# A change to a kernel

A Trainium2 kernel in Tile for eight cores. Each change is traced through the code before it is run; then its result is given, and at the end why.

## The inputs

From the reference program:

~~~python
D_MODEL = 2048
BATCH = 1
SEQ = 512
DEPTH = 1
CHUNK = 64
N_MIXERS = 2
N_RWKV = (DEPTH + N_MIXERS - 1) // N_MIXERS
N_MAMBA = DEPTH // N_MIXERS
RWKV_HEAD = 64
RWKV_HEADS = D_MODEL // RWKV_HEAD
LORA_DECAY = 96
LORA_ICLR = 96
LORA_VALUE = 64
LORA_GATE = 256
GN_EPS = 64e-5
SSM_INNER = 2 * D_MODEL
SSM_HEAD = 64
SSM_HEADS = SSM_INNER // SSM_HEAD
SSM_GROUPS = 8
SSM_HPG = SSM_HEADS // SSM_GROUPS
SSM_STATE = 128
SSM_CONV = 4
SSM_BC = SSM_GROUPS * SSM_STATE
SSM_CONV_DIM = SSM_INNER + 2 * SSM_BC
SSM_PROJ = SSM_INNER + SSM_CONV_DIM + SSM_HEADS
FFN_HIDDEN = 5504
FFN_CONV = 3
RMS_EPS = 1e-6
N_MOD = 6
kernel_name = "rwkv7_mamba2_convffn_sandwich_adaln_trunk"
~~~

The reference program's inputs, by name, type and shape, before any split over the cores:

~~~text
x: bfloat16 [1, 512, 2048]
c: bfloat16 [1, 2048]
ada_w: bfloat16 [2048, 12288]
ada_b: bfloat16 [12288]
ada_table: bfloat16 [1, 12288]
norm_mix_pre: bfloat16 [1, 2048]
norm_mix_post: bfloat16 [1, 2048]
norm_ffn_pre: bfloat16 [1, 2048]
norm_ffn_post: bfloat16 [1, 2048]
rwkv_mu: bfloat16 [1, 6, 2048]
rwkv_w_rkv: bfloat16 [1, 3, 2048, 2048]
rwkv_w0: bfloat16 [1, 2048]
rwkv_w1: bfloat16 [1, 2048, 96]
rwkv_w2: bfloat16 [1, 96, 2048]
rwkv_a0: bfloat16 [1, 2048]
rwkv_a1: bfloat16 [1, 2048, 96]
rwkv_a2: bfloat16 [1, 96, 2048]
rwkv_v0: bfloat16 [0, 2048]
rwkv_v1: bfloat16 [0, 2048, 64]
rwkv_v2: bfloat16 [0, 64, 2048]
rwkv_g1: bfloat16 [1, 2048, 256]
rwkv_g2: bfloat16 [1, 256, 2048]
rwkv_k_k: bfloat16 [1, 2048]
rwkv_k_a: bfloat16 [1, 2048]
rwkv_r_k: bfloat16 [1, 32, 64]
rwkv_ln_w: bfloat16 [1, 2048]
rwkv_ln_b: bfloat16 [1, 2048]
rwkv_w_o: bfloat16 [1, 2048, 2048]
ssm_w_in: bfloat16 [0, 2048, 10304]
ssm_conv_w: bfloat16 [0, 4, 6144]
ssm_conv_b: bfloat16 [0, 6144]
ssm_dt_bias: bfloat16 [0, 64]
ssm_a_log: bfloat16 [0, 64]
ssm_d: bfloat16 [0, 64]
ssm_norm: bfloat16 [0, 4096]
ssm_w_out: bfloat16 [0, 4096, 2048]
ffn_w_in: bfloat16 [1, 2048, 11008]
ffn_conv_w: bfloat16 [1, 3, 11008]
ffn_conv_b: bfloat16 [1, 11008]
ffn_w_out: bfloat16 [1, 5504, 2048]
~~~

## The kernel

This version passes the check below.

~~~python
from contextlib import ExitStack
import ml_dtypes
import numpy as np
import concourse.bass as bass
from concourse import mybir
F = mybir.dt.float32
BF = mybir.dt.bfloat16
A = mybir.AluOpType
ACT = mybir.ActivationFunctionType
GROUPS = [list(range(8))]
ALL = ("core_a", "core_b", "hbm")
D = 2048
T = 512
EXPM05 = 0.6065306597126334
PSUM = bass.MemoryType.PSUM
def input_shard_spec():
    c2 = (None, ALL)
    return {
        "norm_mix_pre": c2,
        "norm_mix_post": c2,
        "norm_ffn_pre": c2,
        "norm_ffn_post": c2,
        "rwkv_w_rkv": (None, None, None, ALL),
        "rwkv_w0": c2,
        "rwkv_w1": (None, None, ALL),
        "rwkv_w2": (None, None, ALL),
        "rwkv_a0": c2,
        "rwkv_a1": (None, None, ALL),
        "rwkv_a2": (None, None, ALL),
        "rwkv_g2": (None, None, ALL),
        "rwkv_k_k": c2,
        "rwkv_k_a": c2,
        "rwkv_r_k": (None, ALL, None),
        "rwkv_ln_w": c2,
        "rwkv_ln_b": c2,
        "rwkv_w_o": (None, ALL, None),
        "ffn_w_out": (None, ALL, None),
    }
def _consts():
    bf = ml_dtypes.bfloat16
    p = np.arange(128)
    ident = np.eye(128, dtype=np.float32)
    same = (p[:, None] // 32) == (p[None, :] // 32)
    strict = (same & (p[None, :] > p[:, None])).astype(np.float32)
    incl = (same & (p[None, :] >= p[:, None])).astype(np.float32)
    bd32 = same.astype(np.float32)
    ones_bd = ((p[:, None] // 64) == (p[None, :] // 64)).astype(np.float32)
    id64 = np.concatenate([np.eye(64), np.eye(64)], 0).astype(np.float32)
    cb = np.concatenate([ident, strict, incl, incl, ones_bd, ones_bd / 64.0, id64, ident - ones_bd / 64.0, strict.T], 1).astype(bf)
    i = p % 32
    j = np.arange(32)
    low = (i[:, None] > j[None, :]).astype(np.float32)
    up = (i[:, None] < j[None, :]).astype(np.float32)
    id32 = (i[:, None] == j[None, :]).astype(np.float32)
    cf = np.concatenate([low, up, id32, bd32, (p[:, None] // 8 == p[None, :] // 8) / float(D)], 1).astype(np.float32)
    sel = (p[None, :] % 8 == np.arange(8)[:, None]).astype(np.float32)
    return cb, cf, sel.astype(bf)
def kernel(tc, ins, outs):
    nc = tc.nc
    V, S, G, PE = nc.vector, nc.scalar, nc.gpsimd, nc.tensor
    out = outs[0]
    rid = nc.sync.partition_id()
    cb_np, cf_np, sel_np = _consts()
    cb_d = nc.inline_tensor(cb_np, name="cst_b")
    cf_d = nc.inline_tensor(cf_np, name="cst_f")
    sel_d = nc.inline_tensor(sel_np, name="cst_s")
    root = ExitStack()
    def pool(name, bufs=1, space=None, stack=root, side="left"):
        if space is None:
            return stack.enter_context(tc.tile_pool(name=name, bufs=bufs, side=side))
        return stack.enter_context(tc.tile_pool(name=name, bufs=bufs, space=space))
    with root:
        cp = pool("cst")
        cb = cp.tile([128, cb_np.shape[1]], BF, name="cb")
        cf = cp.tile([128, cf_np.shape[1]], F, name="cf")
        ident = cb[:, 0:128]
        m_k = cb[:, 128:512]
        ones_bd = cb[:, 512:640]
        mean_bd = cb[:, 640:768]
        id64 = cb[:, 768:832]
        cent_bd = cb[:, 832:960]
        low_bd = cb[:, 960:1088]
        up_bd = cb[:, 128:256]
        low, up, id32 = cf[:, 0:32], cf[:, 32:64], cf[:, 64:96]
        bd32 = cf[:, 96:224]
        pairm = cf[:, 224:352]
        seg = cp.tile([128, T], F, name="seg")
        G.memset(seg[:], 1.0)
        G.memset(seg[:, 0::32], 0.0)
        sel = cp.tile([8, 128], BF, name="sel")
        xr = cp.tile([128, 4, 256], BF, name="xr")
        frow = cp.tile([48, 128], BF, name="frow")
        st2 = cp.tile([128, 32], F, name="st2")
        crow = cp.tile([16, 128], BF, name="crow")
        nc.sync.dma_start(out=crow[:], in_=ins["c"].rearrange("o (k p) -> (o k) p", p=128))
        b20 = cp.tile([128, 3], F, name="b20")
        G.memset(b20[:, 0:1], 6.931471805599453)
        G.memset(b20[:, 1:2], 64e-5)
        G.memset(b20[:, 2:3], 1e-6)
        th = cp.tile([16, 128], F, name="th")
        S.activation(th[:], crow[:], ACT.Tanh, scale=0.5)
        ph = ExitStack()
        px = ExitStack()
        pps = ExitStack()
        pp = pool("prep", stack=pps)
        hp_ = pool("ph", stack=ph)
        xp = pool("px", stack=px, side="right")
        xs = [xp.tile([128, D], BF, name=f"x{tb}") for tb in range(4)]
        csl = xp.tile([16, 128], BF, name="csl")
        adab = xp.tile([1, 2, 256], BF, name="adab")
        adat = xp.tile([1, 2, 256], BF, name="adat")
        nrow = xp.tile([1, 256], BF, name="nrow")
        badd = xp.tile([1, 2, 256], F, name="badd")
        mrow = xp.tile([1, 2, 256], F, name="mrow")
        srow = xp.tile([1, 2, 256], F, name="srow")
        grow = xp.tile([8, 512], F, name="grow")
        st = xp.tile([128, 8], F, name="st")
        ada1 = xp.tile([128, 16, 2, 256], BF, name="ada1")
        ada_v = ins["ada_w"].rearrange("(k p) (j r c) -> r p k j c", p=128, j=6, r=8)
        bt = ins["ada_b"].rearrange("(j r c) -> r j c", j=6, r=8)
        tt_ = ins["ada_table"].rearrange("o (j r c) -> r o j c", j=6, r=8)
        nc.sync.dma_start(out=adab[:], in_=bt[bass.ds(rid, 1), 0:2, :])
        nc.sync.dma_start(out=adat[:], in_=tt_[bass.ds(rid, 1), :, 0:2, :].squeeze(0))
        nc.scalar.dma_start(out=cb[:], in_=cb_d[:])
        for q in range(4):
            for j in range(2):
                nc.sync.dma_start(
                    out=ada1[:, 4 * q : 4 * q + 4, j, :],
                    in_=ada_v[bass.ds(rid, 1), :, 4 * q : 4 * q + 4, j, :].squeeze(0),
                )
        nc.scalar.dma_start(out=nrow[:], in_=ins["norm_mix_pre"][:, :])
        for tb in range(4):
            nc.sync.dma_start(out=xs[tb][:], in_=ins["x"][0, tb * 128 : (tb + 1) * 128, :])
        vrow = cp.tile([128, 128], BF, name="vrow")
        G.memset(vrow[:], 0.0)
        nc.scalar.dma_start(out=vrow[0:96, :], in_=ins["rwkv_mu"].rearrange("o m (k p) -> (o m k) p", p=128))
        nc.scalar.dma_start(out=cf[:], in_=cf_d[:])
        lw = hp_.tile([128, 16, 96], BF, name="lw")
        lwm = hp_.tile([128, 16, 96], BF, name="lwm")
        G.memset(lw[:], 0.0)
        G.memset(lwm[:], 0.0)
        hT = hp_.tile([128, 16, 520], BF, name="hT")
        xx = hp_.tile([128, 16, T], BF, name="xx")
        G.memset(hT[:, :, 0:8], 0.0)
        nc.scalar.dma_start(out=lw[:, :, 0:12], in_=ins["rwkv_w1"][0].rearrange("(k p) n -> p k n", p=128))
        nc.scalar.dma_start(out=lw[:, :, 32:44], in_=ins["rwkv_a1"][0].rearrange("(k p) n -> p k n", p=128))
        g1v = ins["rwkv_g1"][0].rearrange("(k p) (h r i) -> r p k h i", p=128, h=2, r=8)
        for h in range(2):
            nc.sync.dma_start(out=lw[:, :, 64 + 16 * h : 80 + 16 * h], in_=g1v[bass.ds(rid, 1), :, :, h, :].squeeze(0))
        for i, n in enumerate(["rwkv_w0", "rwkv_a0", "rwkv_k_k", "rwkv_k_a", "rwkv_ln_w", "rwkv_ln_b"]):
            nc.scalar.dma_start(out=vrow[96 + 2 * i : 98 + 2 * i, :], in_=ins[n].rearrange("o (k p) -> (o k) p", p=128))
        nc.scalar.dma_start(out=vrow[108:110, :], in_=ins["rwkv_r_k"].rearrange("o (k h) c -> (o k) (h c)", k=2))
        w_rkv = hp_.tile([128, 3, 16, 256], BF, name="w_rkv")
        wv = ins["rwkv_w_rkv"][0].rearrange("j (k p) n -> j p k n", p=128)
        w2 = hp_.tile([96, 256], BF, name="w2")
        a2 = hp_.tile([96, 256], BF, name="a2")
        g2 = hp_.tile([128, 2, 256], BF, name="g2")
        for j in (1, 0, 2):
            for q in range(2):
                nc.sync.dma_start(out=w_rkv[:, j, 8 * q : 8 * q + 8, :], in_=wv[j, :, 8 * q : 8 * q + 8, :])
            if j == 1:
                nc.sync.dma_start(out=w2[:], in_=ins["rwkv_w2"][0])
                nc.sync.dma_start(out=a2[:], in_=ins["rwkv_a2"][0])
                nc.sync.dma_start(out=g2[:], in_=ins["rwkv_g2"][0].rearrange("(h p) n -> p h n", p=128))
        pb = ExitStack()
        ps_l = pool("ps_l", bufs=2, space=PSUM, stack=pb)
        pa = ExitStack()
        ps_a = pool("ps_a", space=PSUM, stack=pa)
        ps_t = pool("ps_t", bufs=2, space=PSUM, stack=pa)
        V.scalar_tensor_tensor(th[:], th[:], 1.0, crow[:], op0=A.add, op1=A.mult)
        V.tensor_scalar(csl[:], th[:], 0.5, None, op0=A.mult)
        pst = ps_a.tile([128, 256], BF, name="pst")
        PE.transpose(pst[:, 0:16], csl[:], ident[0:16, 0:16])
        cT = cp.tile([128, 16], BF, name="cT")
        V.tensor_copy(cT[:], pst[:, 0:16])
        pst2 = ps_a.tile([128, 256], BF, name="pst2")
        vT = cp.tile([128, 128], F, name="vT")
        PE.transpose(pst2[:, 0:96], vrow[0:96, :], ident[0:96, 0:96])
        V.tensor_copy(vT[:, 0:96], pst2[:, 0:96])
        muT = vT[:, 0:96].rearrange("p (m k) -> p m k", m=6)
        for off, m, w in ((0, 3, 12), (32, 4, 12), (64, 5, 32)):
            V.tensor_tensor(lwm[:, :, off : off + w], lw[:, :, off : off + w], muT[:, m, :].unsqueeze(2).broadcast_to([128, 16, w]), op=A.mult)
        g1ps = ps_a.tile([1, 512], F, name="g1ps")
        for k in range(16):
            PE.matmul(g1ps[:], lhsT=cT[:, k : k + 1], rhs=ada1[:, k, :, :].rearrange("p j c -> p (j c)"), start=(k == 0), stop=(k == 15))
        V.tensor_tensor(badd[:], adab[:], adat[:], op=A.add)
        V.tensor_tensor(mrow[:], g1ps[:].rearrange("p (j c) -> p j c", j=2), badd[:], op=A.add)
        V.scalar_tensor_tensor(srow[:, 0, :], mrow[:, 1, :], 1.0, nrow[:], op0=A.add, op1=A.mult)
        V.tensor_copy(srow[:, 1, :], mrow[:, 0, :])
        with tc.collective(replica_groups=GROUPS, shared_outs=[grow[:]], sems=1) as cc:
            inc = cc.remote_dma_broadcast_einops(
                grow[:], srow[:].rearrange("p j c -> p (j c)"), remote_sem=cc.sems[0], repeat="R p f -> S (R p) f")
            cc.wait_inc(cc.sems[0], inc, acquire=[grow[:]])
        for tb in range(4):
            jk = xx[:, 4 * tb : 4 * tb + 4, :].rearrange("p a b -> p (a b)")
            if tb % 2 == 0:
                S.activation(jk, xs[tb][:], ACT.Square, accum_out=st[:, tb : tb + 1])
            else:
                V.scalar_tensor_tensor(jk, xs[tb][:], 1.0, xs[tb][:], op0=A.mult, op1=A.mult, accum_out=st[:, tb : tb + 1])
            S.activation(st[:, 4 + tb : 5 + tb], st[:, tb : tb + 1], ACT.Sqrt, scale=1.0 / D, bias=b20[:, 2:3])
            V.reciprocal(st[:, 4 + tb : 5 + tb], st[:, 4 + tb : 5 + tb])
            V.tensor_scalar(xs[tb][:], xs[tb][:], st[:, 4 + tb : 5 + tb], None, op0=A.mult)
        gps = ps_a.tile([128, 2, 2, 8], F, name="pst")
        for j in range(2):
            for h in range(2):
                o = j * 256 + h * 128
                PE.transpose(gps[:, j, h, :], grow[:, o : o + 128], id32[0:8, 0:8])
        g1T = cp.tile([128, 2, 16], F, name="g1T")
        V.tensor_copy(g1T[:].rearrange("p j (r h) -> p j h r", h=2), gps[:])
        plo = ps_l.tile([96, T], F, name="pl")
        lsd = hp_.tile([96, T], BF, name="lsd")
        def lora1(k):
            PE.matmul(plo[:], lhsT=lw[:, k, :], rhs=hT[:, k, 8:520], start=(k == 0), stop=False)
            PE.matmul(plo[:], lhsT=lwm[:, k, :], rhs=xx[:, k, :], start=False, stop=(k == 15))
        for k in range(16):
            pt = ps_t.tile([128, T], BF, name="pt")
            for tb in range(4):
                PE.transpose(pt[:, tb * 128 : (tb + 1) * 128], xs[tb][:, k * 128 : (k + 1) * 128], ident)
            if k % 4:
                S.activation(hT[:, k, 8:520], pt[:], ACT.Identity, scale=g1T[:, 0, k : k + 1], bias=g1T[:, 1, k : k + 1])
            else:
                V.tensor_scalar(hT[:, k, 8:520], pt[:], g1T[:, 0, k : k + 1], g1T[:, 1, k : k + 1], op0=A.mult, op1=A.add)
            V.tensor_tensor(xx[:, k, :], hT[:, k, 7:519], hT[:, k, 8:520], op=A.subtract)
            if k > 1:
                lora1(k - 2)
        PE.transpose(pst2[:, 128:142], vrow[96:110, :], ident[96:110, 96:110])
        V.tensor_copy(vT[:, 96:110], pst2[:, 128:142])
        w0T, a0T, kkT, kaT, lnw, lnb, rkT = (vT[:, 96 + 2 * i : 98 + 2 * i] for i in range(7))
        hw0 = cp.tile([128, 2], F, name="hw0")
        V.tensor_scalar(hw0[:], w0T, 0.5, None, op0=A.mult)
        ha0 = cp.tile([128, 2], F, name="ha0")
        V.tensor_scalar(ha0[:], a0T, 0.5, None, op0=A.mult)
        omka = cp.tile([128, 2], F, name="omka")
        V.tensor_scalar(omka[:], kaT, -1.0, 1.0, op0=A.mult, op1=A.add)
        nka = cp.tile([128, 2], F, name="nka")
        V.tensor_scalar(nka[:], kaT, -1.0, None, op0=A.mult)
        pa.close()
        lora1(14)
        lora1(15)
        S.activation(lsd[0:12, :], plo[0:12, :], ACT.Tanh)
        V.tensor_copy(lsd[32:44, :], plo[32:44, :])
        S.activation(lsd[64:96, :], plo[64:96, :], ACT.Tanh, scale=0.5)
        V.tensor_scalar(lsd[64:96, :], lsd[64:96, :], 0.5, 0.5, op0=A.mult, op1=A.add)
        lgw = hp_.tile([96, T], BF, name="lgw")
        lga = hp_.tile([96, T], BF, name="lga")
        lgg = hp_.tile([128, 2, T], BF, name="lgg")
        with tc.collective(replica_groups=GROUPS, shared_outs=[lgw[:], lga[:], lgg[:]], sems=3) as cc:
            inc = cc.remote_dma_broadcast_einops(lgw[:], lsd[0:12, :], remote_sem=cc.sems[0], repeat="R i t -> S (R i) t")
            cc.wait_inc(cc.sems[0], inc, acquire=[lgw[:]])
            inc = cc.remote_dma_broadcast_einops(lga[:], lsd[32:44, :], remote_sem=cc.sems[1], repeat="R i t -> S (R i) t")
            cc.wait_inc(cc.sems[1], inc, acquire=[lga[:]])
            inc = cc.remote_dma_broadcast_einops(lgg[:], lsd[64:96, :], remote_sem=cc.sems[2], repeat="R (h i) t -> S (R i) h t", sizes={"h": 2})
            cc.wait_inc(cc.sems[2], inc, acquire=[lgg[:]])
        ld = pp.tile([128, 2, T], F, name="ld", tag="ld")
        aT = pp.tile([128, 2, T], BF, name="aT")
        gT = pp.tile([128, 2, T], BF, name="gT")
        rT = pp.tile([128, 2, T], BF, name="rT")
        kT = pp.tile([128, 2, T], BF, name="kT")
        vvT = pp.tile([128, 2, T], BF, name="vvT")
        mp = pool("mix", bufs=8, stack=ph)
        ps_r = pool("ps_r", bufs=2, space=PSUM, stack=pb)
        def project(j, dst):
            pr_ = [ps_r.tile([128, T], F, name=f"prk{c}") for c in range(2)]
            for k in range(16):
                t1 = mp.tile([128, T], BF, name="t1")
                if k % 2 == 0:
                    V.tensor_scalar(t1[:], xx[:, k, :], muT[:, j, k : k + 1], None, op0=A.mult)
                else:
                    S.activation(t1[:], xx[:, k, :], ACT.Copy, scale=muT[:, j, k : k + 1])
                V.tensor_tensor(t1[:], t1[:], hT[:, k, 8:520], op=A.add)
                for c in range(2):
                    PE.matmul(pr_[c][:], lhsT=w_rkv[:, j, k, c * 128 : (c + 1) * 128], rhs=t1[:], start=(k == 0), stop=(k == 15))
            for c in range(2):
                S.activation(dst[:, c, :], pr_[c][:], ACT.Copy)
        project(1, kT)
        for c in range(2):
            cs_ = slice(c * 128, (c + 1) * 128)
            pz = ps_l.tile([128, T], F, name="pl")
            PE.matmul(pz[:], lhsT=w2[:, cs_], rhs=lgw[:], start=True, stop=True)
            S.activation(ld[:, c, :], pz[:], ACT.Tanh, scale=0.5, bias=hw0[:, c : c + 1])
            pz = ps_l.tile([128, T], F, name="pl")
            PE.matmul(pz[:], lhsT=a2[:, cs_], rhs=lga[:], start=True, stop=True)
            S.activation(aT[:, c, :], pz[:], ACT.Tanh, scale=0.5, bias=ha0[:, c : c + 1])
            pz = ps_l.tile([128, T], F, name="pl")
            PE.matmul(pz[:], lhsT=g2[:, 0, cs_], rhs=lgg[:, 0, :], start=True, stop=False)
            PE.matmul(pz[:], lhsT=g2[:, 1, cs_], rhs=lgg[:, 1, :], start=False, stop=True)
            S.activation(gT[:, c, :], pz[:], ACT.Copy)
        V.tensor_scalar(ld[:], ld[:], 1.0, -0.5 * EXPM05, op0=A.add, op1=A.mult)
        V.tensor_scalar(aT[:], aT[:], -0.5, -0.5, op0=A.mult, op1=A.add)
        project(0, rT)
        project(2, vvT)
        pb.close()
        px.close()
        ph.close()
        late = ExitStack()
        lp = pool("late", stack=late, side="right")
        a2p = pool("ada2", bufs=8, stack=late, side="right")
        adab2 = lp.tile([1, 4, 256], BF, name="adab2")
        adat2 = lp.tile([1, 4, 256], BF, name="adat2")
        nrow2 = lp.tile([1, 3, 256], BF, name="nrow2")
        badd2 = lp.tile([1, 4, 256], F, name="badd2")
        srow2 = lp.tile([1, 4, 256], F, name="srow2")
        nc.sync.dma_start(out=adab2[:], in_=bt[bass.ds(rid, 1), 2:6, :])
        nc.sync.dma_start(out=adat2[:], in_=tt_[bass.ds(rid, 1), :, 2:6, :].squeeze(0))
        for i, n in enumerate(["norm_mix_post", "norm_ffn_pre", "norm_ffn_post"]):
            nc.sync.dma_start(out=nrow2[:, i, :], in_=ins[n][:, :])
        grow2 = cp.tile([8, 1024], F, name="grow2")
        gst = {}
        def late_gemv(i):
            if i > 3:
                return
            hf, kh_ = i // 2, i % 2
            if kh_ == 0:
                gst["ps"] = ps2.tile([1, 512], F, name="g2ps")
            for q in range(4 * kh_, 4 * kh_ + 4):
                at = a2p.tile([128, 2, 2, 256], BF, name="at")
                for j in range(2):
                    nc.sync.dma_start(out=at[:, :, j, :], in_=ada_v[bass.ds(rid, 1), :, 2 * q : 2 * q + 2, 2 + 2 * hf + j, :].squeeze(0))
                for k in range(2):
                    PE.matmul(
                        gst["ps"][:], lhsT=cT[:, 2 * q + k : 2 * q + k + 1], rhs=at[:, k, :, :].rearrange("p j c -> p (j c)"),
                        start=(q == 0 and k == 0), stop=(q == 7 and k == 1))
            if kh_ == 1:
                sl = slice(2 * hf, 2 * hf + 2)
                G.tensor_tensor(badd2[:, sl, :], adab2[:, sl, :], adat2[:, sl, :], op=A.add)
                V.tensor_tensor(badd2[:, sl, :], gst["ps"][:].rearrange("p (j c) -> p j c", j=2), badd2[:, sl, :], op=A.add)
        def late_post():
            G.tensor_tensor(srow2[:, 0, :], badd2[:, 0, :], nrow2[:, 0, :], op=A.mult)
            G.tensor_copy(srow2[:, 1, :], badd2[:, 1, :])
            G.tensor_tensor(srow2[:, 2, :], badd2[:, 2, :], nrow2[:, 1, :], op=A.mult)
            G.tensor_tensor(srow2[:, 2, :], srow2[:, 2, :], nrow2[:, 1, :], op=A.add)
            G.tensor_tensor(srow2[:, 3, :], badd2[:, 3, :], nrow2[:, 2, :], op=A.mult)
            with tc.collective(replica_groups=GROUPS, shared_outs=[grow2[:]], sems=1) as cc:
                inc = cc.remote_dma_broadcast_einops(
                    grow2[:], srow2[:].rearrange("p j c -> p (j c)"), remote_sem=cc.sems[0], repeat="R p f -> S (R p) f")
                cc.wait_inc(cc.sems[0], inc, acquire=[grow2[:]])
        grow2b = cp.tile([8, 1024], BF, name="grow2b")
        gmb = cp.tile([128, 4, 256], BF, name="gmb")
        fT = cp.tile([128, 48], F, name="fT")
        def late_rows(ps):
            V.tensor_copy(grow2b[:], grow2[:])
            for i in range(2):
                po = ps.tile([128, 512], F, name="p3")
                PE.matmul(po[:], lhsT=sel[:], rhs=grow2b[:, 512 * i : 512 * i + 512], start=True, stop=True)
                S.activation(gmb[:, 2 * i : 2 * i + 2, :], po[:].rearrange("p (a c) -> p a c", a=2), ACT.Copy)
            pf_ = ps.tile([128, 48], BF, name="p3")
            PE.transpose(pf_[:], frow[:], ident[0:48, 0:48])
            V.tensor_copy(fT[:], pf_[:])
        scs = ExitStack()
        sp = pool("scan", stack=scs)
        scs1 = ExitStack()
        sp1 = pool("scan1", stack=scs1, side="right")
        pc_ = ExitStack()
        ps1 = pool("ps1", bufs=2, space=PSUM, stack=pc_)
        ps2 = pool("ps2", bufs=1, space=PSUM, stack=pc_)
        psl = pool("psl", bufs=5, space=PSUM, stack=pc_)
        def big(name, dt=BF, p_=None):
            return (p_ or sp1).tile([128, 2, T], dt, name=name)
        arz = sp1.tile([128, 2, 2, 4, 2, 128], BF, name="arz")
        qz = sp.tile([128, 2, 2, T], BF, name="qz", tag="qz")
        mbd = sp.tile([128, 16, 2, 128], BF, name="mbd", tag="mbd")
        for par in range(2):
            o = slice(64 * (1 - par), 64 * (1 - par) + 64)
            G.memset(arz[o, par], 0.0)
        kk0, sq = big("kk0"), big("sq")
        for c in range(2):
            V.tensor_scalar(kk0[:, c, :], kT[:, c, :], kkT[:, c : c + 1], None, op0=A.mult)
        V.tensor_tensor(sq[:], kk0[:], kk0[:], op=A.mult)
        rn = sp1.tile([128, 2, T], F, name="rn")
        rnb = big("rnb")
        for c in range(2):
            pss = ps1.tile([128, T], F, name="p1")
            PE.matmul(pss[:], lhsT=ones_bd, rhs=sq[:, c, :], start=True, stop=True)
            V.tensor_scalar(rn[:, c, :], pss[:], 1e-24, None, op0=A.max)
        S.activation(rn[:], rn[:], ACT.Ln, scale=float(2.0**20))
        S.activation(rnb[:], rn[:], ACT.Exp, scale=-0.5, bias=b20[:, 0:1])
        cs = big("cs", F)
        csx = big("csx", F)
        e1, e2, e3 = big("e1"), big("e2"), big("e3")
        for c in range(2):
            V.tensor_tensor_scan(cs[:, c, :], seg[:], ld[:, c, :], 0.0, op0=A.mult, op1=A.add)
            G.tensor_tensor(csx[:, c, :], cs[:, c, :], ld[:, c, :], op=A.subtract)
            S.activation(e2[:, c, :], cs[:, c, :], ACT.Exp, scale=-1.0)
            S.activation(e3[:, c, :], csx[:, c, :], ACT.Exp)
        kkn = big("kkn")
        ah, bh, kh, rh = big("ah"), big("bh"), big("kh"), big("rh", BF, sp)
        for c in range(2):
            V.tensor_tensor(kkn[:, c, :], kk0[:, c, :], rnb[:, c, :], op=A.mult)
            V.tensor_tensor(bh[:, c, :], kkn[:, c, :], aT[:, c, :], op=A.mult)
            V.tensor_tensor(bh[:, c, :], bh[:, c, :], e2[:, c, :], op=A.mult)
            V.tensor_tensor(ah[:, c, :], kkn[:, c, :], e3[:, c, :], op=A.mult)
            for par in range(2):
                z = slice(64 * par, 64 * par + 64)
                V.tensor_copy(arz[z, par, c, :, 0, :], ah[z, c, :].rearrange("p (t i) -> p t i", i=128))
        pwa = sp.tile([128, 2, 16, 2, 128], BF, name="pwa", tag="pwa")
        pwb = sp.tile([128, 2, 16, 2, 128], BF, name="pwb", tag="pwb")
        pws = [pwa[:, 0], pwa[:, 1], pwb[:, 0], pwb[:, 1], pwa[:, 0]]
        pw0 = pws[0]
        for tb in range(4):
            ts_ = slice(tb * 128, (tb + 1) * 128)
            for f in range(2):
                pn = psl.tile([128, 4, 128], F, name="pn")
                for c in range(2):
                    for par in range(2):
                        a_ = arz[:, par, c, tb, 0, :]
                        b_ = bh[:, c, ts_]
                        PE.matmul(pn[:, 2 * c + par, :], lhsT=b_ if f else a_, rhs=a_ if f else b_, start=True, stop=True)
                V.tensor_tensor(pw0[:, 4 * tb : 4 * tb + 4, f, :], pn[:], (up_bd if f else low_bd).unsqueeze(1).broadcast_to([128, 4, 128]), op=A.mult)
        k2 = big("k2")
        bp, kp = big("bp"), big("kp")
        rk = big("rk", BF, sp)
        pcs = sp1.tile([128, 2, 16], F, name="pcs")
        pcb = sp1.tile([128, 2, 16], BF, name="pcb")
        dp = sp.tile([128, 16, 2, 64], BF, name="dp", tag="dp")
        x0 = sp.tile([128, 4, 2, 2, 128], BF, name="x0", tag="x0")
        wu = sp.tile([128, 4, 2, 2, 128], BF, name="wu", tag="wu")
        lkr = sp.tile([128, 4, 2, 2, 384], BF, name="lkr", tag="lkr")
        tok = {nm: sp.tile([128, 4, 2, 128], BF, name="tk_" + nm) for nm in ("v", "b", "k")}
        def to_tokens(nm, srct):
            pt = ps1.tile([128, 4, 2, 128], BF, name="p1")
            for tb in range(4):
                for c in range(2):
                    PE.transpose(pt[:, tb, c, :], srct[:, c, tb * 128 : (tb + 1) * 128], ident)
            if nm == "a":
                V.tensor_copy(x0[:, :, :, :, 0:64], pt[:].rearrange("p t c (q j) -> p t c q j", q=2))
            else:
                S.activation(tok[nm][:], pt[:], ACT.Copy)
        def scores(tb):
            ts_ = slice(tb * 128, (tb + 1) * 128)
            for c in range(2):
                for par in range(2):
                    pk = ps1.tile([128, 384], F, name="p1")
                    PE.matmul(pk[:, 0:256], lhsT=kh[:, c, ts_], rhs=arz[:, par, c, tb].rearrange("p a i -> p (a i)"), start=True, stop=True)
                    PE.matmul(pk[:, 256:384], lhsT=bh[:, c, ts_], rhs=arz[:, par, c, tb, 1, :], start=True, stop=True)
                    V.tensor_tensor(lkr[:, tb, c, par, :], pk[:], m_k, op=A.mult)
        def lakv(tb):
            pv = ps1.tile([128, 2, 2, 64], F, name="p1")
            for c in range(2):
                for par in range(2):
                    PE.matmul(pv[:, c, par, :], lhsT=lkr[:, tb, c, par, 0:128], rhs=tok["v"][:, tb, c, 64 * par : 64 * par + 64], start=True, stop=True)
            S.activation(x0[:, tb, :, :, 64:128], pv[:], ACT.Copy)
        S.activation(e1[:], cs[:], ACT.Exp)
        S.activation(pcs[:], cs[:, :, 31::32], ACT.Exp)
        V.tensor_copy(pcb[:], pcs[:])
        for c in range(2):
            V.tensor_scalar(k2[:, c, :], aT[:, c, :], nka[:, c : c + 1], omka[:, c : c + 1], op0=A.mult, op1=A.add)
        V.tensor_tensor(k2[:], k2[:], kT[:], op=A.mult)
        V.tensor_tensor(kh[:], k2[:], e2[:], op=A.mult)
        V.tensor_tensor(rh[:], rT[:], e1[:], op=A.mult)
        for par in range(2):
            z = slice(64 * par, 64 * par + 64)
            for c in range(2):
                S.activation(arz[z, par, c, :, 1, :], rh[z, c, :].rearrange("p (t i) -> p t i", i=128), ACT.Copy)
        for c in range(2):
            pcbc = pcb[:, c, :].unsqueeze(2).broadcast_to([128, 16, 32])
            for d_, s_ in ((bp, bh), (kp, kh)):
                G.tensor_tensor(d_[:, c, :].rearrange("p (n i) -> p n i", i=32), s_[:, c, :].rearrange("p (n i) -> p n i", i=32), pcbc, op=A.mult)
        G.tensor_tensor(rk[:], rT[:], k2[:], op=A.mult)
        for par in range(2):
            o = slice(64 * (1 - par), 64 * (1 - par) + 64)
            G.memset(qz[o, par], 0.0)
            G.memset(mbd[o, :, :, 64 * par : 64 * par + 64], 0.0)
        for c in range(2):
            G.tensor_tensor(
                dp[:, :, c, :], pcb[:, c, :].unsqueeze(2).broadcast_to([128, 16, 64]),
                id64.unsqueeze(1).broadcast_to([128, 16, 64]), op=A.mult)
        def extra(step, tb):
            n = 4 * step + tb
            if n == 0:
                to_tokens("v", vvT)
            elif n == 1:
                to_tokens("a", ah)
            elif 2 <= n < 6:
                scores(n - 2)
                lakv(n - 2)
            elif n == 8:
                to_tokens("b", bp)
            elif n == 9:
                to_tokens("k", kp)
            if n >= 6 and n % 3 == 0:
                late_gemv((n - 6) // 3)
        nev = [0]
        def evac(dst, src):
            nev[0] += 1
            if nev[0] % 5 in (0, 2, 4):
                S.activation(dst, src, ACT.Copy)
            else:
                V.tensor_copy(dst, src)
        def square(step, tb):
            cur = pws[step]
            nx = pws[step + 1]
            for f in range(2):
                pn = psl.tile([128, 4, 128], F, name="pn")
                for h in range(4):
                    g = 4 * tb + h
                    PE.matmul(pn[:, h, :], lhsT=cur[:, g, 1 - f, :], rhs=cur[:, g, f, :], start=True, stop=True)
                evac(nx[:, 4 * tb : 4 * tb + 4, f, :], pn[:])
        def apply(step, tb):
            src, dst = (x0, wu) if step % 2 == 0 else (wu, x0)
            px_ = psl.tile([128, 4, 128], F, name="pn")
            xs_ = src[:, tb].rearrange("p c q x -> p (c q x)")
            PE.matmul(px_[:].rearrange("p h x -> p (h x)"), lhsT=ident, rhs=xs_, start=True, stop=False, skip_group_check=True)
            for h in range(4):
                PE.matmul(px_[:, h, :], lhsT=pws[step][:, 4 * tb + h, 1, :], rhs=src[:, tb, h // 2, h % 2, :], start=False, stop=(h == 3), skip_group_check=True)
            evac(dst[:, tb].rearrange("p c q x -> p (c q) x"), px_[:])
        for step in range(4):
            for tb in range(4):
                square(step, tb)
                extra(step, tb)
                if step > 1:
                    apply(step - 2, tb)
        for step in range(2, 5):
            for tb in range(4):
                apply(step, tb)
        late_post()
        scs1.close()
        late.close()
        pc_.close()
        wip = pool("w_in", side="right")
        w_o = wip.tile([128, 2, D], BF, name="w_o")
        w_out = wip.tile([128, 6, D], BF, name="w_out")
        w_in = wip.tile([128, 16, 1392], BF, name="w_in")
        G.memset(w_in[:, :, 1328:1344], 0.0)
        wiv = ins["ffn_w_in"][0].rearrange("(k p) (s r c) -> r p k s c", p=128, s=2, r=8)
        nc.sync.dma_start(out=w_o[:], in_=ins["rwkv_w_o"][0].rearrange("(k p) n -> p k n", p=128))
        nc.sync.dma_start(out=sel[:], in_=sel_d[:])
        xrv = ins["x"].rearrange("o (b r q) (h c) -> r o b (q h) c", b=4, r=8, h=8)
        for b in range(4):
            nc.sync.dma_start(out=xr[:, b, :], in_=xrv[bass.ds(rid, 1), 0, b].squeeze(0))
        G.memset(frow[:], 0.0)
        cw = ins["ffn_conv_w"].rearrange("o t (s r c) -> r o t s c", s=2, r=8)
        cbv = ins["ffn_conv_b"].rearrange("o (s r c) -> r o s c", s=2, r=8)
        for s in range(2):
            for t in range(4):
                src = (cw[bass.ds(rid, 1), 0, t, s, :] if t < 3 else cbv[bass.ds(rid, 1), 0, s, :])
                r0 = (s * 4 + t) * 6
                nc.sync.dma_start(out=frow[r0 : r0 + 5, :], in_=src[:, 0:640].rearrange("o (k p) -> (o k) p", p=128))
                nc.sync.dma_start(out=frow[r0 + 5 : r0 + 6, 0:48], in_=src[:, 640:688])
        for q in range(2):
            ks = slice(8 * q, 8 * q + 8)
            for s in range(2):
                src = wiv[bass.ds(rid, 1), :, ks, s, :].squeeze(0)
                nc.sync.dma_start(out=w_in[:, ks, 640 * s : 640 * s + 640], in_=src[:, :, 0:640])
                nc.sync.dma_start(out=w_in[:, ks, 1280 + 64 * s : 1328 + 64 * s], in_=src[:, :, 640:688])
        nc.sync.dma_start(out=w_out[:, 0:5, :], in_=ins["ffn_w_out"][0, 0:640, :].rearrange("(k p) n -> p k n", p=128))
        nc.sync.dma_start(out=w_out[0:48, 5, :], in_=ins["ffn_w_out"][0, 640:688, :])
        pg = ExitStack()
        psy = pool("psy", bufs=1, space=PSUM, stack=pg)
        pss_ = pool("pss", bufs=1, space=PSUM, stack=pg)
        ps4 = pool("ps4", bufs=1, space=PSUM, stack=pg)
        pf = ExitStack()
        psm = pool("psm", bufs=1, space=PSUM, stack=pf)
        pMN = psm.tile([128, 4, 2, 2, 2, 64], F, name="pMN")
        nt = sp.tile([128, 4, 4, 2, 64], BF, name="nt", tag="nt")
        def chunk_maps(tb):
            v = tb % 2
            for cc_ in range(4):
                for par in range(2):
                    z = slice(64 * par, 64 * par + 64)
                    PE.matmul(pMN[z, cc_, v, 0], lhsT=ident[z, z], rhs=dp[z, 4 * tb + cc_, :, :], start=True, stop=False, skip_group_check=True)
            for c in range(2):
                for op in range(3):
                    for par in range(2):
                        for cc_ in range(4):
                            rs = slice(32 * cc_, 32 * cc_ + 32)
                            z = slice(64 * par, 64 * par + 64)
                            Bt = tok["b"][rs, tb, c, 64 * par : 64 * par + 64]
                            Kt = tok["k"][rs, tb, c, 64 * par : 64 * par + 64]
                            Vt = tok["v"][rs, tb, c, 64 * par : 64 * par + 64]
                            if op == 0:
                                PE.matmul(pMN[z, cc_, v, 0, c], lhsT=wu[rs, tb, c, par, 0:64], rhs=Bt, start=False, stop=False, skip_group_check=True)
                            elif op == 1:
                                PE.matmul(pMN[z, cc_, v, 1, c], lhsT=Bt, rhs=wu[rs, tb, c, par, 64:128], start=False, stop=False, skip_group_check=True)
                            else:
                                PE.matmul(pMN[z, cc_, v, 1, c], lhsT=Kt, rhs=Vt, start=False, stop=(c == 1), skip_group_check=True)
            for par in range(2):
                z = slice(64 * par, 64 * par + 64)
                dst = mbd[z, 4 * tb : 4 * tb + 4, :, 64 * par : 64 * par + 64]
                if par:
                    S.activation(dst, pMN[z, :, v, 0], ACT.Copy)
                else:
                    V.tensor_copy(dst, pMN[z, :, v, 0])
            S.activation(nt[:, tb], pMN[:, :, v, 1], ACT.Copy)
        yps = [psy.tile([128, T], F, name=f"y{c}") for c in range(2)]
        sal = sp.tile([128, 16, 2, 64], BF, name="sal", tag="dp")
        def y_local(c, tb):
            ts_ = slice(tb * 128, (tb + 1) * 128)
            for par in range(2):
                z = slice(64 * par, 64 * par + 64)
                PE.matmul(yps[c][z, ts_], lhsT=wu[:, tb, c, par, 64:128], rhs=lkr[:, tb, c, par, 256:384], start=(tb == 0), stop=False, skip_group_check=True)
                PE.matmul(yps[c][z, ts_], lhsT=tok["v"][:, tb, c, 64 * par : 64 * par + 64], rhs=lkr[:, tb, c, par, 128:256], start=False, stop=False, skip_group_check=True)
        def q_map(c):
            pq = ps4.tile([128, T], F, name="p3")
            for par in range(2):
                z = slice(64 * par, 64 * par + 64)
                PE.matmul(pq[z, :], lhsT=ident[z, z], rhs=rh[z, c, :], start=True, stop=False, skip_group_check=True)
            for tb in range(4):
                ts_ = slice(tb * 128, (tb + 1) * 128)
                for par in range(2):
                    z = slice(64 * par, 64 * par + 64)
                    PE.matmul(pq[z, ts_], lhsT=wu[:, tb, c, par, 0:64], rhs=lkr[:, tb, c, par, 256:384], start=False, stop=(tb == 3), skip_group_check=True)
            for par in range(2):
                z = slice(64 * par, 64 * par + 64)
                S.activation(qz[z, par, c, :], pq[z, :], ACT.Copy)
        def bonus(c):
            pm = ps4.tile([128, T], F, name="p3")
            PE.matmul(pm[:], lhsT=ones_bd, rhs=rk[:, c, :], start=True, stop=True)
            V.tensor_tensor(rk[:, c, :], pm[:], vvT[:, c, :], op=A.mult)
            V.tensor_scalar(rk[:, c, :], rk[:, c, :], lnb[:, c : c + 1], None, op0=A.add)
            V.tensor_tensor(rk[:, c, :], rk[:, c, :], gT[:, c, :], op=A.mult)
            V.tensor_scalar(gT[:, c, :], gT[:, c, :], lnw[:, c : c + 1], None, op0=A.mult)
        def y_state(ci):
            us = slice(ci * 32, ci * 32 + 32)
            for c in range(2):
                for par in range(2):
                    PE.matmul(yps[c][64 * par : 64 * par + 64, us], lhsT=sal[:, ci, c, :], rhs=qz[:, par, c, us], start=False, stop=(ci == 15), skip_group_check=True)
        for c in range(2):
            V.tensor_scalar(rk[:, c, :], rk[:, c, :], rkT[:, c : c + 1], None, op0=A.mult)
        chunk_maps(0)
        chunk_maps(1)
        for ci in range(16):
            tb, cc_ = ci // 4, ci % 4
            if ci == 0:
                V.tensor_copy(sal[:, 1], nt[:, 0, 0])
            elif ci < 15:
                pS = pss_.tile([128, 2, 64], F, name="pS")
                for c in range(2):
                    PE.matmul(pS[:, c, :], lhsT=mbd[:, ci, c, :], rhs=sal[:, ci, c, :], start=True, stop=True)
                V.tensor_tensor(sal[:, ci + 1], pS[:], nt[:, tb, cc_], op=A.add)
            if ci in (2, 4):
                chunk_maps(2 if ci == 2 else 3)
            if ci in (3, 5):
                q_map((ci - 3) // 2)
            if 6 <= ci < 14:
                y_local((ci - 6) // 4, (ci - 6) % 4)
            if ci in (7, 9):
                bonus((ci - 7) // 2)
            if ci == 11:
                late_rows(ps4)
                S.activation(st2[:, 31:32], gmb[:, 3, 255:256], ACT.Ln, scale=0.0, bias=b20[:, 1:2])
            if ci >= 14:
                for k in range(7 * (ci - 14) + 1, 7 * (ci - 14) + 8):
                    y_state(k)
        y_state(15)
        pf.close()
        ps5 = pool("ps5", bufs=4, space=PSUM, stack=pg)
        yb = big("yb", BF, sp)
        yc2 = sp.tile([128, 2, T], BF, name="yc2", tag="x0")
        rs_ = sp.tile([128, 2, T], F, name="rs_", tag="wu")
        ybf = big("ybf", BF, sp)
        for c in range(2):
            S.activation(yb[:, c, :], yps[c][:], ACT.Copy)
        pms = []
        for c in range(2):
            pm = ps5.tile([128, T], F, name="p5")
            PE.matmul(pm[:], lhsT=cent_bd, rhs=yb[:, c, :], start=True, stop=True)
            S.activation(yc2[:, c, :], pm[:], ACT.Square)
            V.tensor_copy(ybf[:, c, :], pm[:])
        for c in range(2):
            pm = ps5.tile([128, T], F, name="p5")
            PE.matmul(pm[:], lhsT=mean_bd, rhs=yc2[:, c, :], start=True, stop=True)
            S.activation(rs_[:, c, :], pm[:], ACT.Ln, bias=b20[:, 1:2])
        rsb = sp.tile([128, 2, T], BF, name="rsb", tag="dp")
        for c in range(2):
            S.activation(rsb[:, c, :], rs_[:, c, :], ACT.Exp, scale=-0.5)
            V.tensor_tensor(gT[:, c, :], gT[:, c, :], rsb[:, c, :], op=A.mult)
            V.tensor_tensor(yb[:, c, :], ybf[:, c, :], gT[:, c, :], op=A.mult)
            V.tensor_tensor(yb[:, c, :], yb[:, c, :], rk[:, c, :], op=A.add)
        S.activation(st2[:, 31:32], rsb[:, 1, 511:512], ACT.Sqrt, scale=0.0, bias=b20[:, 1:2])
        pg.close()
        part = sp.tile([128, 4, D], BF, name="part", tag="pwb")
        rc = sp.tile([128, 4, 8, 256], BF, name="rc", tag="pwa")
        pho = ExitStack()
        pso = pool("pso", bufs=4, space=PSUM, stack=pho)
        psq = pool("psq", bufs=1, space=PSUM, stack=pho)
        uu = sp.tile([128, 4, 256], F, name="uu", tag="wu")
        junk2 = cp.tile([128, 256], BF, name="junk2")
        x1 = sp.tile([128, 4, 256], F, name="x1", tag="qz")
        xn2 = sp.tile([128, 4, 256], BF, name="xn2", tag="x0")
        h2s = sp.tile([128, 4, 16, 16], BF, name="h2s", tag="nt")
        h2a = sp.tile([128, 4, 8, 16, 16], BF, name="h2a", tag="lkr")
        def piece(t, tb):
            return t[:, 128 * tb : 128 * tb + 128]
        def rstd(dst, src, pr):
            PE.matmul(pr, lhsT=pairm, rhs=src, start=True, stop=True)
            S.activation(dst, pr, ACT.Sqrt, bias=b20[:, 2:3])
            V.reciprocal(dst, dst)
        prs = psq.tile([128, 8], F, name="prs")
        def acc_rows(tb):
            pacc = psq.tile([128, 256], F, name=f"pacc{tb % 2}")
            for r in range(8):
                PE.matmul(pacc[:], lhsT=ident, rhs=rc[:, tb, r, :], start=(r == 0), stop=(r == 7))
            S.activation(junk2[:], pacc[:], ACT.Square, accum_out=st2[:, tb : tb + 1])
            V.tensor_tensor(uu[:, tb, :], pacc[:], gmb[:, 0, :], op=A.mult)
        def pair_stat(p, n):
            o = 8 * n + 2 * p
            rstd(st2[:, o + 4 : o + 6], st2[:, o : o + 2], prs[:, 4 * n + 2 * p : 4 * n + 2 * p + 2])
        def pair_res(p):
            for tb in (2 * p, 2 * p + 1):
                V.scalar_tensor_tensor(x1[:, tb, :], uu[:, tb, :], st2[:, 4 + tb : 5 + tb], xr[:, tb, :], op0=A.mult, op1=A.add)
                S.activation(junk2[:], x1[:, tb, :], ACT.Square, accum_out=st2[:, 8 + tb : 9 + tb])
            for tb in (2 * p, 2 * p + 1):
                V.tensor_tensor(uu[:, tb, :], x1[:, tb, :], gmb[:, 2, :], op=A.mult)
        def pair_h2(p):
            for tb in (2 * p, 2 * p + 1):
                V.scalar_tensor_tensor(xn2[:, tb, :], uu[:, tb, :], st2[:, 12 + tb : 13 + tb], gmb[:, 1, :], op0=A.mult, op1=A.add)
            for tb in (2 * p, 2 * p + 1):
                ph2 = psq.tile([128, 2, 128], BF, name=f"ph2{tb % 2}", tag=f"pacc{tb % 2}")
                for g in range(2):
                    PE.transpose(ph2[:, g, :], xn2[:, tb, 128 * g : 128 * g + 128], ident)
                dst = h2s[:, tb].rearrange("p (h g) q -> p g h q", g=2)
                src = ph2[:].rearrange("p g (q h) -> p g h q", h=8)
                if tb % 2:
                    S.activation(dst, src, ACT.Copy)
                else:
                    V.tensor_copy(dst, src)
        with tc.collective(replica_groups=GROUPS, shared_outs=[rc[:], h2a[:]], sems=8) as cc:
            def project_o(tb):
                for n in range(4):
                    po = pso.tile([128, 512], F, name="po")
                    for c in range(2):
                        PE.matmul(po[:], lhsT=piece(yb[:, c, :], tb), rhs=w_o[:, c, n * 512 : (n + 1) * 512], start=(c == 0), stop=(c == 1))
                    if n % 2:
                        S.activation(part[:, tb, n * 512 : (n + 1) * 512], po[:], ACT.Copy)
                    else:
                        V.tensor_copy(part[:, tb, n * 512 : (n + 1) * 512], po[:])
                inc = cc.remote_dma_broadcast_einops(
                    rc[:, tb], part[:, tb, :], remote_sem=cc.sems[tb],
                    rearrange="R (S p) (h c) -> S (p h) R c", sizes={"h": 8, "S": 8})
                cc.wait_inc(cc.sems[tb], inc, acquire=[rc[:, tb]])
            def send_h2(f):
                inc = cc.remote_dma_broadcast_einops(
                    h2a[:, f].rearrange("p r k t -> p r (k t)"), h2s[:, f].rearrange("p k t -> p (k t)"), remote_sem=cc.sems[4 + f], repeat="R p f -> S p R f")
                cc.wait_inc(cc.sems[4 + f], inc, acquire=[h2a[:, f]])
            with tc.manual_schedule():
                project_o(0)
                project_o(1)
                project_o(2)
                acc_rows(0)
                project_o(3)
                acc_rows(1)
                pair_stat(0, 0)
                pair_res(0)
                acc_rows(2)
                pair_stat(0, 1)
                acc_rows(3)
                pair_h2(0)
                pair_stat(1, 0)
                pair_res(1)
                send_h2(0)
                send_h2(1)
                pair_stat(1, 1)
                pair_h2(1)
                send_h2(2)
                send_h2(3)
        pho.close()
        ffs = ExitStack()
        fp = pool("ffn", bufs=2, stack=ffs)
        cvs = [pp.tile([128, 2, T], F, name="cv0", tag="ld"), sp.tile([128, 2, T], F, name="cv1", tag="x0")]
        tgs = sp.tile([128, 2, T], F, name="tg", tag="dp")
        pfi = ExitStack()
        psu = pool("psu", bufs=3, space=PSUM, stack=pfi)
        psv = pool("psv", bufs=4, space=PSUM, stack=pfi)
        psp = pool("psp", space=PSUM, stack=pfi)
        hid = sp.tile([128, 6, T], BF, name="hid", tag="mbd")
        def conv(ps, n, s, j):
            u = fp.tile([128, 528], BF, name=f"u{s}")
            G.memset(u[0:n, 0:16], 0.0)
            S.activation(u[0:n, 16:528], ps, ACT.Copy)
            o = cvs[s][:, j % 2]
            w = [fT[0:n, (s * 4 + t) * 6 + j : (s * 4 + t) * 6 + j + 1] for t in range(4)]
            V.tensor_scalar(o[0:n, :], u[0:n, 16:528], w[2], w[3], op0=A.mult, op1=A.add)
            V.scalar_tensor_tensor(o[0:n, :], u[0:n, 15:527], w[1], o[0:n, :], op0=A.mult, op1=A.add)
            V.scalar_tensor_tensor(o[0:n, :], u[0:n, 14:526], w[0], o[0:n, :], op0=A.mult, op1=A.add)
            return o
        for j in (0, 5, 1, 2, 3, 4):
            n = 128 if j < 5 else 48
            if j < 5:
                cols = [(128 * j, 128), (640 + 128 * j, 128)]
            else:
                cols = [(1280, 112)]
            pus = [psu.tile([128, T], F, name="pu") for _ in cols]
            for f in range(2) if j == 0 else (None,):
                for pu, (o, m) in zip(pus, cols):
                    for k in range(16):
                        dst, rhs = pu[0:m, :], h2a[:, :, :, k, :]
                        if f is not None:
                            dst, rhs = pu[0:m, 256 * f : 256 * f + 256], h2a[:, 2 * f : 2 * f + 2, :, k, :]
                        PE.matmul(
                            dst.rearrange("p (b r q) -> p b r q", r=8, q=16), lhsT=w_in[:, k, o : o + m], rhs=rhs,
                            start=(k == 0), stop=(k == 15), skip_group_check=True)
            gsrc = pus[0][0:n, :]
            vsrc = pus[1][0:n, :] if j < 5 else pus[0][64:112, :]
            cg = conv(gsrc, n, 0, j)
            cv = conv(vsrc, n, 1, j)
            tg = tgs[:, j % 2]
            S.activation(tg[0:n, :], cg[0:n, :], ACT.Tanh, scale=0.5)
            V.scalar_tensor_tensor(tg[0:n, :], tg[0:n, :], 1.0, cg[0:n, :], op0=A.add, op1=A.mult)
            V.scalar_tensor_tensor(hid[0:n, j, :], tg[0:n, :], 0.5, cv[0:n, :], op0=A.mult, op1=A.mult)
        fr = [fp.tile([128, 256], BF, name=f"fr{i}", bufs=1) for i in range(4)]
        fin = sp.tile([128, 4, 8, 256], BF, name="fin", tag="pwa")
        xo_ = sp.tile([128, 4, 256], BF, name="xo", tag="nt")
        xo = [xo_[:, i] for i in range(4)]
        pr4 = psp.tile([128, 4], F, name="pr4")
        ov = out.rearrange("o (b r q) (h c) -> o b (q h) r c", b=4, r=8, h=8)
        def ffn_out(tb, mid=None):
            pvs = [psv.tile([128, 512], F, name="pv") for _ in range(4)]
            def mm(j, nq):
                n = 128 if j < 5 else 48
                PE.matmul(pvs[nq][:], lhsT=piece(hid[0:n, j, :], tb), rhs=w_out[0:n, j, nq * 512 : (nq + 1) * 512], start=(j == 0), stop=(j == 4))
            def evac_part(nq):
                if nq % 2:
                    S.activation(part[:, tb, nq * 512 : (nq + 1) * 512], pvs[nq][:], ACT.Copy)
                else:
                    V.tensor_copy(part[:, tb, nq * 512 : (nq + 1) * 512], pvs[nq][:])
            order = (0, 5, 1, 2, 3, 4)
            if tb == 0:
                for j in order:
                    for nq in range(4):
                        mm(j, nq)
            for nq in range(4):
                if tb > 0:
                    for j in order:
                        mm(j, nq)
                if nq == 0 and mid is not None:
                    rows_b(mid)
                evac_part(nq)
        def send(sc, gs):
            outs_ = [fr[t][:] for t in sc] + [fin[:, t] for t in gs]
            with tc.collective(replica_groups=GROUPS, shared_outs=outs_, shared_ins=[part[:, t, :] for t in sc], sems=len(outs_)) as cc:
                inc = {}
                for i, t in enumerate(sc):
                    inc[i] = cc.remote_dma_broadcast_einops(
                        fr[t][:], part[:, t, :], remote_sem=cc.sems[i],
                        reduce="R (S p) (h c) -> S (p h) c", sizes={"h": 8, "S": 8}, op=A.add)
                for i, t in enumerate(gs):
                    i += len(sc)
                    inc[i] = cc.remote_dma_broadcast_einops(fin[:, t], xo[t], remote_sem=cc.sems[i], repeat="R p f -> S p R f")
                for i, t in enumerate(sc):
                    cc.wait_inc(cc.sems[i], inc[i], acquire=[fr[t][:]], acquire_for_writing=[part[:, t, :]])
                for i, t in enumerate(gs):
                    i += len(sc)
                    cc.wait_inc(cc.sems[i], inc[i], acquire=[fin[:, t]])
            for t in gs:
                nc.sync.dma_start(out=ov[0, t], in_=fin[:, t])
        def rows_a(tb):
            S.activation(junk2[:], fr[tb][:], ACT.Square, accum_out=st2[:, 16 + tb : 17 + tb])
            V.tensor_tensor(uu[:, tb, :], fr[tb][:], gmb[:, 3, :], op=A.mult)
        def rows_b(tb):
            rstd(st2[:, 20 + tb : 21 + tb], st2[:, 16 + tb : 17 + tb], pr4[:, tb : tb + 1])
            V.scalar_tensor_tensor(xo[tb], uu[:, tb, :], st2[:, 20 + tb : 21 + tb], x1[:, tb, :], op0=A.mult, op1=A.add)
        with tc.manual_schedule(engines={mybir.EngineType.PE, mybir.EngineType.Activation, mybir.EngineType.DVE}):
            ffn_out(0)
            S.activation(st2[:, 31:32], hid[:, 4, 0:1], ACT.Sqrt, scale=0.0, bias=b20[:, 1:2])
            send([0], [])
            ffn_out(1)
            rows_a(0)
            send([1], [])
            ffn_out(2, 0)
            rows_a(1)
            send([2], [0])
            ffn_out(3, 1)
            rows_a(2)
            rows_b(2)
            send([3], [1, 2])
            rows_a(3)
            rows_b(3)
            send([], [3])
        pfi.close()
        ffs.close()
        scs.close()
        pps.close()
~~~

## The check

Each version is built for the chip and then run in the instruction-level simulator with its race detector on. The run must end, and the outputs must be finite and agree with the reference within bounds. A version can fail by a data race, a semaphore race, a deadlock, NaN or inf, wrong values, a read of memory that it has not written, or a refusal by the build. The simulator fills memory that was never written with NaN and refuses most reads of bytes that still belong to an earlier tile. Tile gives a tile its slot at its first write; tiles of one tag take their slots in the order in which the code first writes them, while other ready work may be reordered; a deadlock over slots is found when the kernel is built. The race detector takes semaphore waits and drains, with what follows from them, as order. Queue order serves between TensorE's matmuls and transposes, except in the row-tile case below; on another engine it does not order a compute instruction's write after an earlier compute instruction's read, whatever the distance. It also counts as data races, when nothing orders them, two engines on one PSUM bank and 32-partition quadrant, reads included; two matmuls from different row tiles of one tiling mode into one bank and quadrant; and two Pool instructions in which different Q7 cores both read or both write the same 16 partitions, the cores being counted from each operand's start partition. A wait on an engine's compute instruction covers its earlier compute instructions. Most reads of SBUF or PSUM bytes last written under another tensor's name are refused, padding included.

## Change 1, to the kernel above

~~~diff
--- before.py
+++ after.py
@@ -855,14 +855,14 @@
             send([0], [])
             ffn_out(1)
             rows_a(0)
-            send([1], [])
+            send([1], [0])
             ffn_out(2, 0)
             rows_a(1)
-            send([2], [0])
+            send([2], [1])
             ffn_out(3, 1)
             rows_a(2)
             rows_b(2)
-            send([3], [1, 2])
+            send([3], [2])
             rows_a(3)
             rows_b(3)
             send([], [3])
~~~

### Trace

1. The diff has three hunks in the closing `manual_schedule` block, all changing only the gather list `gs` of `send`.
 - `send([1], [])` becomes `send([1], [0])`: this adds a broadcast of `xo[0]` into `fin[:, 0]`, one more semaphore (1 to 2), and an output DMA for block 0.
 - `send([2], [0])` becomes `send([2], [1])`: gathers `xo[1]` instead of `xo[0]`, still 2 semaphores.
 - `send([3], [1, 2])` becomes `send([3], [2])`: gathers `xo[2]` only, so 3 semaphores become 2.
 - `send([], [3])` is unchanged. No shape, pool, tag or PSUM bank changes.

2. Coverage of the output. The gather lists are now [], [0], [1], [2], [3]. Each `t` in 0..3 appears once, so `nc.sync.dma_start(out=ov[0, t], in_=fin[:, t])` runs once per block and no output block is missed or written twice.

3. Semaphore counts. `sems=len(outs_)` with `outs_` being `sc` entries plus `gs` entries: for `send([1], [0])` that is 2. Index 0 serves `fr[1]`, index 0 + len(sc) = 1 serves `fin[:, 0]`. Each semaphore has one broadcast and one `wait_inc`. For `send([3], [2])` the indices are again 0 and 1. Each wait matches a single increment source, so the counts agree.

4. Who writes `xo[t]`? The only writer is in `rows_b`: `V.scalar_tensor_tensor(xo[tb], uu[:, tb, :], st2[:, 20 + tb : 21 + tb], x1[:, tb, :], ...)`. Calls to it are:
 - `rows_b(0)`, through `mid` in `ffn_out(2, 0)`, at `nq == 0`;
 - `rows_b(1)`, through `mid` in `ffn_out(3, 1)`;
 - `rows_b(2)` and `rows_b(3)`, explicitly in the block.

5. Walk of the new order by hand.
 - `ffn_out(0)`, `send([0], [])`, `ffn_out(1)` with `mid=None`, so no `rows_b`.
 - `rows_a(0)` writes `st2[:, 16:17]` and `uu[:, 0, :]` only.
 - `send([1], [0])` issues `cc.remote_dma_broadcast_einops(fin[:, 0], xo[0], ...)`. Writes to `xo_` so far: none.
 - `ffn_out(2, 0)` then performs `rows_b(0)`, the first write of `xo_` in the program.
 Question: does anything put the write ahead of the read? Dependencies follow the traced code order, in which the read comes first, so the later write is at most held behind the read. No edge makes the read wait for `rows_b(0)`, and `manual_schedule` fixes DVE order as written.

6. Could `xo[0]` hold valid data from elsewhere? `xo_ = sp.tile([128, 4, 256], BF, name="xo", tag="nt")` shares its slot with `nt` (4*4*2*64*2 = 4096 bytes per partition) and `h2s` (4*16*16*2 = 2048 bytes). The pool `sp` has `bufs=1`, so there is one slot. `xo_` takes 4*256*2 = 2048 bytes, the same offset as `h2s`. Its last writer before the read is `pair_h2`, under the name `h2s`. The bytes behind `xo[0]` are thus either not yet given to `xo_` at all, its slot coming with the first write, or still carry the FFN input pieces. A read of them under `xo` is a read of memory not written by that tile.

7. Second place: `send([2], [1])` stands after `ffn_out(2, 0)` and `rows_a(1)`. `rows_b(0)` has written `xo[0]`, but `xo[1]` is bytes 512..1023 of the partition row and is written by `rows_b(1)` only in `ffn_out(3, 1)`, which follows. The same fault occurs there, with the slot by then belonging to `xo_`.

8. Remaining gathers. `send([3], [2])` follows `rows_b(2)`, which writes `xo[2]`; the order of code is write then read, and the dependence is tracked. `send([], [3])` follows `rows_b(3)`. Both are sound.

9. Reuse of `fin` and `part`. `fin` (tag `pwa`) gets its first write one send earlier; the previous holder `rc` is last read in `acc_rows(3)`, long before. `part[:, 1, :]` is written in `ffn_out(1)` before `send([1], [0])`. These places add no fault.

10. Weighing. The first fault met is the broadcast of `xo[0]` in `send([1], [0])`, certain on every schedule, since its source has no earlier write; the one on `xo[1]` comes second. If the read were let through, block 0 would come out with `h2s` data, hence wrong values, but this read of another tile's bytes is refused before that. A build refusal over a tile read before it has a slot is the nearest alternative. Forecast: failure by a read of memory that was not written or still holds another tile's data.

Verdict before the run: it reads memory that it has not written, or goes out of bounds (chance of passing: 2 in 100).

### Result

The version read memory that it had not written, or went out of bounds.

~~~text
concourse.bass_interp.WorkerFailure: Worker process crashed during simulation: 5 (exit code 1), 8 (exit code 1)
Worker 5 raised RuntimeError: Attempt to read data for sbuf tensor xo_2508 (id: 200) accessed memory that's potentially conflicting with
- h2s_2000 (line 680, id: 177)
(The other workers' errors are in this exception's `raised`, and on stderr.)
~~~

## Trying a fix

Steps 5 to 7 found it: `send([1], [0])` reads `xo[0]` before `rows_b(0)`; the message names xo_2508 over h2s_2000 (line 680). `send([2], [1])` precedes `rows_b(1)` likewise. A repair must put each `rows_b` before its send, keeping the earlier gathers.

~~~diff
--- before.py
+++ after.py
@@ -856,9 +856,11 @@
             ffn_out(1)
             rows_a(0)
+            rows_b(0)
             send([1], [0])
-            ffn_out(2, 0)
+            ffn_out(2)
             rows_a(1)
+            rows_b(1)
             send([2], [1])
-            ffn_out(3, 1)
+            ffn_out(3)
             rows_a(2)
             rows_b(2)
~~~

Every gathered `xo[t]` is now written by `rows_b(t)` after `rows_a(t)` and before its send, the order that `rows_b(2)` and `send([3], [2])` already use. Each `rows_b` still runs once. The new risk is the earlier hand-over of the `nt` and `pwa` slots to `xo_` and `fin`, and TensorE waiting for `fr[t]` before the next `ffn_out`. That wait rests only on earlier sends, so no cycle arises, and the slot dependencies are tracked. Chance of passing: 90 in 100.

The patched version passed the check.

The pass bears out both reordered writes together: each gather now has its source written first. The patch cures the fault and keeps the earlier gathers; the two reorderings were not tested apart, and the patched version was not run on a chip. The `pairm` matmul of `rows_b(0)` and `rows_b(1)`, which waits for `fr[t]`, now stands before the first matmuls of the next `ffn_out`, and `mid` is left unused.

## Why change 1 failed

The rule that decides the case, that most reads of an earlier tile's bytes under another tile's name are refused, comes from the check; the order of read and write comes from the code. In the original kernel `send([2], [0])` stood after `ffn_out(2, 0)`, which protected it.

A chip would give a wrong result as well (not run): the code would push bf16 FFN input pieces to all cores as block 0 of the output.

The trace in hindsight. The forecast before the run was right, and steps 4 to 6 decided it. Their sizes recount correctly.

Step 3 is false in "a single increment source": a `repeat=` push takes 2 from each of eight senders, 16 in all, and the `reduce=` semaphore counts the reads of this core's source by all eight cores, to 64. The conclusion about the semaphores does not change.

Two smaller slips also change nothing. Step 1 speaks of three hunks, but the diff is one hunk with three changed lines. Step 5 says that `rows_a(0)` writes `st2[:, 16:17]` and `uu[:, 0, :]` only, but it also writes `junk2`; it still does not write `xo_`.

The result settles step 10's doubt between a build refusal and a simulator refusal: the kernel was built and the simulator refused the read. The message names the tile but not the block, so it does not show whether the second fault, step 7's, was reached; in code order the read of `xo[0]` comes first.

To carry over. When a send or gather is moved earlier in the code, find the call that writes its source, including one hidden in a helper's argument such as `mid`, and check that it comes first in code order, above all when the source's slot was held by another tile of the same tag.
